# A change to a kernel

A Trainium2 kernel in raw Bass. Each change is traced through the code before it is run; then its result is given, and at the end why.

## The inputs

From the reference program:

~~~python
D_MODEL = 1024
BATCH = 1
SEQ = 1024
DEPTH = 1
CHUNK = 64
N_META = 16
BLOCK = 128
HEAD_DIM = 64
SWA_WINDOW = 128
SWA_WIN_CHUNKS = SWA_WINDOW // CHUNK
SWA_Q_HEADS = 8
SWA_KV_HEADS = 2
SWA_GROUP = SWA_Q_HEADS // SWA_KV_HEADS
SWA_WIDTH = SWA_Q_HEADS * HEAD_DIM
SWA_KV_WIDTH = SWA_KV_HEADS * HEAD_DIM
FOX_HEADS = 8
FOX_WIDTH = FOX_HEADS * HEAD_DIM
RMS_EPS = 1e-6
ATTN_SCALE = HEAD_DIM ** -0.5
NEG_INF = -1e30
IN_SPLITS = (SWA_WIDTH, SWA_KV_WIDTH, SWA_KV_WIDTH, SWA_WIDTH,
             FOX_WIDTH, FOX_WIDTH, FOX_WIDTH, FOX_WIDTH, FOX_HEADS,
             D_MODEL, D_MODEL)
D_IN = sum(IN_SPLITS)
kernel_name = "hybrid_swa_sink_fox_gated_block"
_drawn_inputs = setup_inputs
def setup_inputs(seed: int = 0) -> dict:
    key = jax.random.key(seed)
    ks = jax.random.split(key, 12)
    f32 = jnp.float32
    x = jax.random.normal(ks[0], (BATCH, SEQ, D_MODEL), f32)
    meta_tokens = jax.random.normal(ks[1], (N_META, D_MODEL), f32)
    g_pre = 1.0 + 0.1 * jax.random.normal(ks[2], (DEPTH, D_MODEL), f32)
    w_in = jax.random.normal(ks[3], (DEPTH, D_MODEL, D_IN), f32) * D_MODEL ** -0.5
    b_forget = 3.0 + 0.5 * jax.random.normal(ks[4], (DEPTH, FOX_HEADS), f32)
    b_gate = 0.1 * jax.random.normal(ks[5], (DEPTH, 2, D_MODEL), f32)
    sinks = 0.5 * jax.random.normal(ks[6], (DEPTH, SWA_KV_HEADS, SWA_GROUP), f32)
    w_up_swa = jax.random.normal(ks[7], (DEPTH, SWA_WIDTH, D_MODEL), f32) * SWA_WIDTH ** -0.5
    w_up_fox = jax.random.normal(ks[8], (DEPTH, FOX_WIDTH, D_MODEL), f32) * FOX_WIDTH ** -0.5
    w_out = jax.random.normal(ks[9], (DEPTH, D_MODEL, D_MODEL), f32) * D_MODEL ** -0.5
    g_post = 1.0 + 0.1 * jax.random.normal(ks[10], (DEPTH, D_MODEL), f32)
    return {"x": x, "meta_tokens": meta_tokens, "g_pre": g_pre, "w_in": w_in,
            "b_forget": b_forget, "b_gate": b_gate, "sinks": sinks,
            "w_up_swa": w_up_swa, "w_up_fox": w_up_fox, "w_out": w_out, "g_post": g_post}
def setup_inputs(seed=0):
    import zlib
    import numpy as np
    out = dict(_drawn_inputs(seed))
    spreads = {}
    factors = {}
    for name, (base, spread) in spreads.items():
        noise = np.random.default_rng([zlib.crc32(name.encode()), seed]).standard_normal(out[name].shape)
        drawn = base * np.exp(spread * noise) if base else spread * noise
        out[name] = __import__('jax').numpy.asarray(drawn.astype(out[name].dtype))
    for name, factor in factors.items():
        out[name] = (out[name] * factor).astype(out[name].dtype)
    return out
~~~

## The kernel

This version passes the check below. Parts that the changes do not touch are left out, as marked.

~~~python
from contextlib import ExitStack
import numpy as np
import concourse.bass as bass
from concourse import mybir
F32 = mybir.dt.float32
F32R = mybir.dt.float32r
BF16 = mybir.dt.bfloat16
ALU = mybir.AluOpType
ACT = mybir.ActivationFunctionType
P = 128
D_MODEL = 1024
SEQ = 1024
N_META = 16
LENGTH = SEQ + N_META
HEAD = 64
HEADS = 8
CHUNK = 64
KT = D_MODEL // P
HK = KT // 2
NQ = SEQ // P
NK = NQ + 1
BANK = 512
EPS = 1e-6
SCALE = HEAD ** -0.5
MASK = -1e30
BIG = 3e38
PAIRS = 4
W_SWA = N_META + CHUNK + P
F_LOW = 32
A_ROWS = N_META + CHUNK
HALF = N_META + BANK
COL_QA, COL_KA, COL_VA, COL_ZA = 0, 512, 640, 768
COL_QF, COL_KF, COL_VF, COL_ZF = 1280, 1792, 2304, 2816
COL_FF, COL_GA, COL_GF = 3328, 3336, 4360
TOKENS = [(0, N_META + 2 * P)] + [(N_META + 2 * P * x, 2 * P) for x in range(1, 4)]
PLAIN = [("f", 0), ("ks", 0), ("kf", 0), ("vs", 0), ("vf", 0), ("kf", 1), ("vf", 1), ("kf", 2), ("vf", 2), ("vf", 3),
         ("kf", 3)]
COUPLES = ([(("qf", x), ("qf", x + 1)) for x in (0, 2)] + [(("qs", x), ("qs", x + 1)) for x in (0, 2)]
           + [(("zs", x), ("zs", x + 1)) for x in (0, 2)] + [(("zf", x), ("zf", x + 1)) for x in (0, 2)]
           + [((b, x), (b, x + 1)) for b in ("ga", "gf") for x in (0, 2, 4, 6)])
N_COUPLES = len(COUPLES)
U_RING = 4
V_RING = 4
EARLY_CHUNKS = 12
POOL_GAINS = (3, 4, 6, 7, 8)
SLOTS_A = 4
OPS = 7
PRODUCT_BANKS = 6
SLOTS_B = 6
MAX_BANK, MAX_RING = 6, 2
MAX_START, MAX_PER_HEAD = 13, 11
S_BANKS, MS_BANKS, Y_BANKS, Y_SWA_BANK = (6, 7, 4), (0, 5), (1, 2), 3
S_RING = len(S_BANKS)
PT_RING = 6
PSWA_RING = 2
PROB_RING = 3
FIRST_SLOT = 2
REC_UNITS = ((4, 5, 6, 7, 8), (2, 3, 4, 5, 5))
SECOND_LOADS = ((2, "load_queries", 0), (3, "load_keys", 0), (4, "load_values", 0), (8, "load_z", 0),
                (9, "load_keys", 1), (10, "load_queries", 1), (11, "load_values", 1), (12, "load_z", 1))
NEXT_LOADS = ((1, "load_queries", None), (3, "load_keys", None), (5, "load_values", None), (6, "load_z", None))
UP_BANK = {(0, 0, 0): 6, (0, 0, 1): 7, (1, 0, 0): 4, (1, 0, 1): 3, (0, 1, 0): 1, (0, 1, 1): 0, (1, 1, 0): 5,
           (1, 1, 1): 2}
UP_SLOTS = 3
AGAIN_RING = 3
def steepness(hh):
    return 2.0 ** -hh
# ... lines 68 to 70 left out
    def chunk(e, c):
        kind, j = PLAIN[e]
        st = dict(kind="project", name=PLAIN[e], entry=e, c=c, t0=TOKENS[c][0], w=TOKENS[c][1], k=count["chunk"])
        count["chunk"] += 1
        return st
    def drain(ch):
        st = dict(kind="drain", ch=ch)
        if ch["name"][0] in ("ks", "kf"):
            st["use"] = count["stage"]
            count["stage"] += 2
            st["high"] = count["high"]
            count["high"] += 1
        else:
            count["plain"] += 1
            st["plain"] = count["plain"]
        return st
    def values(e):
        groups = []
        for x, tiles in enumerate((range(0, 4), range(4, 8), range(8, 9))):
            who = ("act", "dve")[count["group"] % 2]
            count[who] += 1
            groups.append(dict(g=count["group"], who=who, n=count[who], tiles=list(tiles), use=count["stage"]))
            count["group"] += 1
            count["stage"] += 1
        return dict(kind="values", entry=e, name=PLAIN[e], groups=groups)
# ... lines 96 to 100 left out
    last = []
# ... lines 102 to 119 left out
        last = now
# ... lines 121 to 157 left out
def products():
    out = []
    for p in range(N_COUPLES + 1):
        if p < N_COUPLES:
            out.append((p, "A11"))
        if p:
            out += [(p - 1, "S4"), (p - 1, "A22")]
        if p < N_COUPLES - 1:
            out += [(p, "S2"), (p, "S1"), (p, "A12"), (p, "S3")]
        elif p == N_COUPLES - 1:
            out += [(p, "A12"), (p, "S2"), (p, "S1"), (p, "S3")]
    return out
def maxima_steps():
    out, n = {}, 0
    for head in range(HEADS):
        start = MAX_START + MAX_PER_HEAD * head
        todo = [(t, x, c0, w, x == len(pieces_of(t)) - 1) for t in range(NQ) for x, (c0, w) in enumerate(pieces_of(t))]
        for y, (t, x, c0, w, last) in enumerate(todo):
            out.setdefault(start + y // 2, []).append(dict(head=head, t=t, x=x, c0=c0, w=w, last=last, n=n,
                                                           final=y == len(todo) - 1))
            n += 1
    return out, n
def pieces_of(t):
    n = t + 1
    k = -(-(N_META + P * n) // BANK)
    per = sorted(n // k + (1 if x < n % k else 0) for x in range(k))
    out, at = [], 0
    for x, c in enumerate(per):
        w = P * c + (N_META if x == 0 else 0)
        out.append((at, w))
        at += w
    return out
def key_tile(q, i):
    r0 = max(BANK * q, P * i - N_META if i else 0)
    w = BANK * (q + 1) - r0
    keys = min(P, LENGTH - P * i)
    shift = r0 - (P * i - N_META)
    masked = min(P - shift, w) if shift < P else 0
    return r0, w, keys, masked, shift
def attention_steps():
    steps = []
    def score(i):
        return item("score", i)
    def trans(i):
        return item("trans", i)
    def item(kind, i):
        return dict(kind=kind, i=i, j=i // NQ, t=i % NQ)
    ITEMS = PAIRS * NQ
# ... lines 206 to 212 left out
        first, last = i == 0, i == 4 * q + 4
# ... lines 214 to 274 left out
    for st in steps:
# ... lines 276 to 302 left out
def build(nc, x, meta_tokens, g_pre, w_in, b_forget, b_gate, sinks, w_up_swa, w_up_fox, w_out, g_post,
# ... lines 304 to 307 left out
    maxima, n_maxima = maxima_steps()
# ... lines 309 to 316 left out
    neg_c_dram = nc.dram_tensor("neg_c_dram", (HEADS, LENGTH), F32).ap()
    kd = nc.dram_tensor("k_dram", (PAIRS + 1, 2, P, LENGTH), F32).ap()
    qd = nc.dram_tensor("q_dram", (2 * PAIRS, 2, P, SEQ), F32).ap()
    vd = nc.dram_tensor("v_dram", (PAIRS + 1, LENGTH, P), F32).ap()
    zd = nc.dram_tensor("z_dram", (2 * PAIRS, P, SEQ), F32).ap()
    gd = nc.dram_tensor("g_dram", (2, KT, P, SEQ), F32).ap()
    max_dram = nc.dram_tensor("max_dram", (HEADS, NQ, P), F32).ap()
    windows = nc.dram_tensor("k_windows", (2, P, NQ, W_SWA), F32).ap()
    with ExitStack() as ctx:
        def sb(name, shape, dt=F32, on=ctx):
            return on.enter_context(nc.sbuf_tensor(name, shape, dt))
        def sem(name):
            return ctx.enter_context(nc.semaphore(name))
        PS = ctx.enter_context(nc.psum_tensor("PS", [P, 8, BANK], F32))
# ... lines 331 to 389 left out
        max_q = sb("max_q", [P, SEQ], F32R, on=ph1)
        max_k = sb("max_k", [P, LENGTH], F32R, on=ph1)
# ... lines 392 to 395 left out
        QA, QB, KA, KB, VF = [None] * 2, [None] * 2, [None] * 2, [None] * 2, [None] * 2
        def query_tiles(n):
            QA[n] = sb(f"QA{n}", [P, 2, SEQ], F32R, on=ph2)
            QB[n] = sb(f"QB{n}", [P, 2, SEQ], F32R, on=ph2)
        def key_tiles(n):
            KA[n] = sb(f"KA{n}", [P, 2, LENGTH], F32R, on=ph2)
            KB[n] = sb(f"KB{n}", [P, 2, LENGTH], F32R, on=ph2)
# ... lines 403 to 445 left out
        def up_tiles(n):
            up_hi[n] = sb(f"up_hi{n}", [P, KT, P], F32R, on=ph3)
            once = ExitStack()
            up_raw[n] = sb(f"up_raw{n}", [P, KT, P], on=once)
            once.close()
            up_lo[n] = sb(f"up_lo{n}", [P, KT, P], F32R, on=ph3)
# ... lines 452 to 459 left out
        ph3.close()
        ident_b = const[:, 0:P]
        causal = const[:, P:2 * P]
        alibi = const[:, 2 * P:]
        def sems(name, n):
            return [sem(f"{name}{i}") for i in range(n)]
        x_loaded = sems("x_loaded", NQ + 1)
        w_loaded = sems("w_loaded", 4)
        const_loaded = sem("const_loaded")
        bf_loaded = sem("bf_loaded")
        g_pre_loaded = sem("g_pre_loaded")
        ident_loaded = sem("ident_loaded")
        neg_c_stored = sem("neg_c_stored")
        staged_a = sems("staged_a", SLOTS_A)
        staged_b = sems("staged_b", SLOTS_B)
        windows_stored = sem("windows_stored")
        dve_chain = sem("dve_chain")
# ... lines 477 to 492 left out
        f_step = sem("f_step")
        f_back = sem("f_back")
        neg_c_ready = sem("neg_c_ready")
        transposed = sem("transposed")
        group_freed = {"act": sem("group_freed_act"), "dve": sem("group_freed_dve")}
        t_val_ready = sem("t_val_ready")
        t_hi_ready = sem("t_hi_ready")
        t_ready = sem("t_ready")
        sums_ready = sem("sums_ready")
        op_hi_ready = sem("op_hi_ready")
        op_ready = sem("op_ready")
        product_done = sem("product_done")
        e1_ready = sem("e1_ready")
        max_loaded = sem("max_loaded")
        max_c_loaded = sem("max_c_loaded")
        max_scored = sem("max_scored")
        max_reduced = sem("max_reduced")
        max_rounded = sem("max_rounded")
        max_turned = sem("max_turned")
        max_copied = sem("max_copied")
        max_stored = sem("max_stored")
        folded = sem("folded")
        consumed = sem("consumed")
        finished = sem("finished")
        halves_cleared = sem("halves_cleared")
        swa_loaded = sem("swa_loaded")
        v_swa_loaded = sem("v_swa_loaded")
        q_swa_loaded = sems("q_swa_loaded", 2)
        fox_first = sems("fox_first", 2)
        fox_loaded = sems("fox_loaded", PAIRS)
        halves_ready = sems("halves_ready", 2)
        z_loaded = sems("z_loaded", 2 * PAIRS)
        ms_filled = sem("ms_filled")
        ms_freed = {"dve": sem("ms_freed_dve"), "act": sem("ms_freed_act")}
# ... lines 527 to 541 left out
        y_split = sem("y_split")
        up_loaded = sems("up_loaded", UP_SLOTS)
        up_hi_ready = sem("up_hi_ready")
        up_ready = sem("up_ready")
        up_done = sem("up_done")
        tanh_loaded = sems("tanh_loaded", 4)
        gated = sem("gated")
        merged = sem("merged")
        m_hi_ready = sem("m_hi_ready")
        m_ready = sem("m_ready")
        wo_loaded = sems("wo_loaded", KT)
        wo_hi_ready = sem("wo_hi_ready")
        wo_ready = sem("wo_ready")
        g_post_loaded = sem("g_post_loaded")
        again_loaded = sems("again_loaded", NQ)
        out_done = sem("out_done")
        out_squared = sem("out_squared")
# ... lines 559 to 564 left out
        def raw_slot(e):
            return (e + 1) % 4
        def plain_slot(e):
            return (e + 1) % 3
        def w_source(slot, kind, j):
            if kind in ("qs", "zs"):
                base = COL_QA if kind == "qs" else COL_ZA
                return [(slot[:, :, g * HEAD:(g + 1) * HEAD],
                         w_v[:, :, base + (j + PAIRS * g) * HEAD:base + (j + PAIRS * g + 1) * HEAD])
                        for g in range(2)]
            if kind == "f":
                return [(slot[:, :, 0:F_LOW], w_v[:, :, COL_FF:COL_FF + F_LOW])]
            base = {"ks": COL_KA, "vs": COL_VA, "qf": COL_QF, "kf": COL_KF, "vf": COL_VF, "zf": COL_ZF,
                    "ga": COL_GA, "gf": COL_GF}[kind] + j * P
            return [(slot, w_v[:, :, base:base + P])]
# ... lines 580 to 589 left out
        for st in steps_a:
# ... lines 591 to 597 left out
        for st in steps_a:
# ... lines 599 to 606 left out
        KS_USES = 16
        def u_part(low, k, t0, w):
            if t0 + w <= HALF:
                return (uA_lo if low else uA_hi)[:, k, t0:t0 + w]
            if k < HK:
                return (uB1_lo if low else uB1_hi)[:, k, t0 - HALF:t0 - HALF + w]
            return (uB2_lo if low else uB2_hi)[:, k - HK, t0 - HALF:t0 - HALF + w]
        def u_group(low, n, half):
            if n <= 4:
                c0, r = (0, N_META) if n == 0 else (N_META + (n - 1) * P, P)
                return (uA_lo if low else uA_hi)[:, HK * half:HK * half + HK, c0:c0 + r]
            c0 = (n - 5) * P
            if half == 0:
                return (uB1_lo if low else uB1_hi)[:, :, c0:c0 + P]
            return (uB2_lo if low else uB2_hi)[:, :, c0:c0 + P]
        def bank4(bank, r):
            return PS[:, bank, :].rearrange("p (k t) -> p k t", k=4)[:, :, 0:r]
        def bank_of(k):
            return U_RING + k % 4
# ... lines 626 to 629 left out
        VALS, TS = 10, 4
        def u_operand(name):
            return {"A11": B11, "S2": [t_hi[1], t_lo[1]], "S1": [t_hi[0], t_lo[0]], "A12": B21,
                    "S3": [t_hi[2], t_lo[2]], "S4": B22, "A22": [t_hi[3], t_lo[3]]}[name]
        def product(p, name):
            return PS[:, at[p, name] % PRODUCT_BANKS, :]
        def op_source(p, name):
            if name[0] == "S":
                return s_sum[:, int(name[1]) - 1]
            slot = raw[:, 2 * (p % 2) + (0 if name[1] == "1" else 1)]
            return slot[:, 0:HK, :] if name[2] == "1" else slot[:, HK:KT, :]
        RESULT = {"A12": (0, 0), "S3": (1, 1), "S4": (0, 1), "A22": (1, 0)}
# ... lines 642 to 672 left out
        N_USES = n_use
        def product_freed(p, name):
            if name == "A11":
                return e1_ready, p + 1
            return folded, fold_n[p, {"S2": "U2", "S1": "U4", "S3": "U3"}.get(name, name)]
        def uses_b(n):
            return [n // SLOTS_B + (1 if s < n % SLOTS_B else 0) for s in range(SLOTS_B)]
        Q_USES = 4 * 4 * 2
        Z_USES = Q_USES + 4 * 4
        def freed_by(r):
            return (consumed, r["consumed"]) if r["kind"][0] == "g" else (finished, r["finished"])
        def q_column(kind, j):
            return q_scale[:, j:j + 1] if kind == "qs" else q_scale[:, PAIRS:PAIRS + 1]
        unit_of = {x: u for u, x in enumerate(units)}
        Q0, Q1 = slice(0, HEAD), slice(HEAD, P)
        PER = len(units) // PAIRS
        def ms_wait(engine, n):
            if n >= 2:
                who, v = ms_uses[n - 2]
                engine.wait_ge(ms_freed[who], v)
        fin_n = {}
        for st in steps_c:
            if st["kind"] == "fin":
                fin_n[st["j"], st["q"]] = len(fin_n) + 1
        Y_SPLITS = sum(1 for st in steps_c if st["kind"] == "split_y")
        SWA_SPLITS = 1 + max(st["n"] for st in steps_c if st["kind"] == "split_y" and st["s"] < PAIRS)
        FOX_LOADS, FIRST_LOADS = 12, 11
        MAX_LOADS = 4
        ITEMS = PAIRS * NQ
        CONST_LOADS = 4
        ALL_CLEARED = 17
        T_ORDER = (0, 2, 1, 3)
# ... lines 705 to 707 left out
        for st in steps_a:
# ... lines 709 to 721 left out
        for st in steps_c:
# ... lines 723 to 733 left out
        def stage_a_free(engine, n):
            if n >= SLOTS_A:
                engine.wait_ge(staged_a[n % SLOTS_A], 16 * (n // SLOTS_A))
        def stage_b_free(engine, n):
            if n >= SLOTS_B:
                engine.wait_ge(staged_b[n % SLOTS_B], 16 * (n // SLOTS_B))
        def stage_a_stored(engine, n):
            for s in range(SLOTS_A):
                engine.wait_ge(staged_a[s], 16 * sum(1 for x in range(n) if x % SLOTS_A == s))
        def stage_b_stored(engine, n):
            for s, v in enumerate(uses_b(n)):
                engine.wait_ge(staged_b[s], 16 * v)
        def prep_waits(engine, i):
            p, name = prods[i]
            if i < OPS - 1:
                engine.wait_ge(chunk_done, last_chunk[8 + i // 2] + 1)
            elif i >= OPS:
                engine.wait_ge(product_done, i - OPS + 1)
            if name[0] == "S":
                engine.wait_ge(sums_ready, 4 * p + {"S1": 1, "S2": 2, "S3": 3, "S4": 4}[name])
            else:
                engine.wait_ge(*couple_target[p, 0 if name[1] == "1" else 1])
        def store_halves(queue, n, who, before):
            for x in range(2):
                cols = slice(x * BANK, (x + 1) * BANK)
                queue.wait_ge(result_ready[who], before + x + 1)
                queue.dma_start(out_v[n][:, cols], result[:, n % 2, cols]).then_inc(out_stored[n % 2], 16)
        def natural(n):
            return PS[:, 2 * (n % 4):2 * (n % 4) + 2, :].rearrange("p a b -> p (a b)")
        def load_queries_fox(queue, j, done, t0, t1, ready=None):
# ... lines 764 to 772 left out
            for h, row in enumerate((HEAD, 0)):
                queue.dma_start(QB[n][row:row + 1, h, cols].bitcast(F32),
                                max_dram[2 * j + h, t0:t1].rearrange("(o t) q -> o (t q)", o=1)).then_inc(done, 16)
        def load_keys_fox(queue, j, done, c0, c1):
            n, cols = j % 2, slice(c0, c1)
            k_hi, k_lo = (kd[1 + j, x][:, cols] for x in range(2))
            for half, src in ((Q0, k_hi), (Q1, k_lo)):
                queue.dma_start(KA[n][half, :, cols].bitcast(F32),
                                src.rearrange("(g r) t -> r g t", g=2)).then_inc(done, 16)
            for h, half in enumerate((Q0, Q1)):
                queue.dma_start(KB[n][half, h, cols].bitcast(F32), k_hi[half]).then_inc(done, 16)
        def load_values(queue, j, done, i0, i1):
            n = j % 2
            queue.dma_start(VF[n][:, i0:min(i1, NQ), :], vd[1 + j, P * i0:min(P * i1, SEQ)].rearrange(
                "(i p) d -> p i d", p=P)).then_inc(done, 16)
            if i1 == NK:
                queue.dma_start(VF[n][0:N_META, NQ, :], vd[1 + j, SEQ:LENGTH]).then_inc(done, 16)
        @block.sync
        def _(sp):
            def load_const(dst, src):
                sp.dma_start(dst, src).then_inc(const_loaded, 16)
            def load_w(e):
                if e >= 4:
                    sp.wait_ge(w_ready, e - 3)
                kind, j = PLAIN[e]
                for dst, src in w_source(raw[:, raw_slot(e)], kind, j):
                    sp.dma_start(dst, src).then_inc(w_loaded[raw_slot(e)], 16)
            def load_couple(p):
                if p < 2:
                    sp.wait_ge(w_ready, 9 + 2 * p)
                else:
                    sp.wait_ge(op_ready, at[p - 2, "A22"] + 1)
                    sp.wait_ge(sums_ready, 4 * (p - 1))
                for x, (kind, j) in enumerate(COUPLES[p]):
                    s = 2 * (p % 2) + x
                    for dst, src in w_source(raw[:, s], kind, j):
                        sp.dma_start(dst, src).then_inc(w_loaded[s], 16)
            def load_x(n):
                if n == 0:
                    sp.dma_start(x_all[0:N_META, 0, :], meta_tokens).then_inc(x_loaded[0], 16)
                else:
                    sp.dma_start(x_all[:, n, :], x_v[n - 1]).then_inc(x_loaded[n], 16)
            def load_queries(j, half):
                cols = slice(half * BANK, (half + 1) * BANK)
                q_hi, q_lo = (qd[j, x].rearrange("(g r) t -> r g t", g=2)[:, :, cols] for x in range(2))
                sp.dma_start(QAs[Q0, :, cols].bitcast(F32), q_hi).then_inc(q_swa_loaded[half], 16)
                sp.dma_start(QAs[Q1, :, cols].bitcast(F32), q_hi).then_inc(q_swa_loaded[half], 16)
                sp.dma_start(QBs[Q0, :, cols].bitcast(F32), q_lo).then_inc(q_swa_loaded[half], 16)
            def load_maxima(head):
                if head:
                    sp.wait_ge(max_scored, n_maxima // HEADS * head)
                    sp.wait_ge(max_reduced, n_maxima // HEADS * head)
                else:
                    stage_b_stored(sp, 8)
                    sp.wait_ge(transposed, count_a["group"])
                if head == HEADS // 2:
                    stage_b_stored(sp, 16)
                j, half = head // 2, (Q0, Q1)[head % 2]
                for part in (Q0, Q1):
                    sp.dma_start(max_q[part].bitcast(F32), qd[PAIRS + j, 0][half]).then_inc(max_loaded, 16)
                for x, part in enumerate((Q0, Q1)):
                    sp.dma_start(max_k[part].bitcast(F32), kd[1 + j, x][half]).then_inc(max_loaded, 16)
                sp.dma_start(max_c[:, :], neg_c_dram[head:head + 1, :].to_broadcast([P, LENGTH])
                             ).then_inc(max_c_loaded, 16)
            def load_up(d):
                if d >= UP_SLOTS:
                    sp.wait_ge(up_done, max(up_number[d - UP_SLOTS, b, c] for b in range(2) for c in range(2)) + 1)
                cols = slice(d * P, (d + 1) * P)
                slot = up_raw[d % UP_SLOTS]
                for g in range(2):
                    sp.dma_start(slot[g * HEAD:(g + 1) * HEAD, 0:PAIRS, :],
                                 wus_v[g][:, :, cols]).then_inc(up_loaded[d % UP_SLOTS], 16)
                sp.dma_start(slot[:, PAIRS:KT, :], wuf_v[:, :, cols]).then_inc(up_loaded[d % UP_SLOTS], 16)
            def load_tanh(m):
                if m >= 4:
                    sp.wait_ge(m_ready, m - 3)
                d, c = m // 2, m % 2
                sp.dma_start(tanh_g[:, m % 4, :, :], gd[:, d, :, c * BANK:(c + 1) * BANK].rearrange("b p t -> p b t")
                             ).then_inc(tanh_loaded[m % 4], 16)
            with nc.allow_non_contiguous_dma(reason="small constants"):
# ... lines 853 to 863 left out
                load_const(const[:, :], const_in.bitcast(BF16)[:, 0:2 * P + W_SWA])
                load_const(sink[:, :], sinks.rearrange("o g h -> o (g h)").to_broadcast([P, HEADS]))
                for b in range(2):
                    load_const(half_bg[:, b, :], b_gate[0, b].rearrange("(k p) -> p k", p=P))
                load_w(3)
                for st in steps_a:
                    if st["kind"] == "split_w" and 1 <= st["entry"] < len(PLAIN) - 3:
                        load_w(st["entry"] + 3)
                    elif st["kind"] == "load_couple":
# ... lines 873 to 876 left out
                    elif st["kind"] == "drain" and "use" in st:
                        ch = st["ch"]
                        kind, j = ch["name"]
                        for x in range(2):
                            n = st["use"] + x
                            sp.wait_ge(low_ready, st["high"] + 1)
                            sp.dma_start(kd[0 if kind == "ks" else 1 + j, x][:, ch["t0"]:ch["t0"] + ch["w"]],
                                         stage_a[:, n % SLOTS_A, 0:ch["w"]].bitcast(F32)
                                         ).then_inc(staged_a[n % SLOTS_A], 16)
# ... lines 886 to 889 left out
                            n, tiles = g["use"], g["tiles"]
# ... lines 891 to 898 left out
                max_loads = {MAX_START - 3: 0}
                for head in range(1, HEADS):
                    max_loads[MAX_START + MAX_PER_HEAD * (head - 1) + 7] = head
                couples_at = {}
                for p in range(2, N_COUPLES):
                    couples_at.setdefault(max(0, at[p - 2, "A22"] - OPS + 1), []).append(p)
                for i, (p, name) in enumerate(prods):
                    if i in max_loads:
                        load_maxima(max_loads[i])
                    for x in couples_at.get(i, []):
                        load_couple(x)
                    if i == 12:
                        stage_a_stored(sp, count_a["stage"])
                        for x in range(2):
                            src = kd[0, x]
                            real = src[:, N_META:].rearrange("p (n w) -> p n w", n=NQ)
                            meta = src[:, 0:N_META].rearrange("p (o w) -> p o w", o=1).to_broadcast(
# ... lines 916 to 932 left out
                            sp.dma_start(q[0][:, cols], stage_b[:, s, :].bitcast(F32)).then_inc(staged_b[s], 16)
                            s = (r["use"] + 1) % SLOTS_B
                            dst = q[1][:, cols]
                        elif kind[0] == "z":
                            dst = zd[j + (0 if kind == "zs" else PAIRS)][:, cols]
                        else:
                            dst = gd[0 if kind == "ga" else 1, j][:, cols]
                        sp.dma_start(dst, stage_b[:, s, :].bitcast(F32)).then_inc(staged_b[s], 16)
                    if i - 1 in turns:
                        j = turns[i - 1]
                        sp.wait_ge(max_copied, j + 1)
                        sp.dma_start(max_dram[2 * j:2 * j + 2].rearrange("h t q -> (h t) q"),
                                     max_rows[:, j % 2, :]).then_inc(max_stored, 16)
                    if i == MAX_START + MAX_PER_HEAD * (HEADS - 1) + 7:
                        sp.wait_ge(max_reduced, n_maxima)
                        sp.wait_ge(max_scored, n_maxima)
                        sp.wait_ge(windows_stored, 16 * 8)
                        for x, rows_ in enumerate((Q0, Q1)):
                            sp.dma_start(kk_s[rows_].bitcast(F32), windows[x].rearrange(
                                "(g r) t w -> r g t w", g=2)).then_inc(swa_loaded, 16)
                    elif (p, name) == (N_COUPLES - 2, "S4"):
                        stage_b_stored(sp, Q_USES)
                        sp.wait_ge(op_ready, len(prods))
                        load_queries(0, 0)
                    elif (p, name) == (N_COUPLES - 1, "S2"):
                        sp.wait_ge(product_done, i + 1)
                        load_values(sp, 0, fox_first[0], 0, 5)
                    elif (p, name) == (N_COUPLES - 1, "S1"):
                        sp.wait_ge(product_done, i + 1)
                        sp.wait_ge(max_stored, 16 * PAIRS)
                        load_queries_fox(sp, 0, fox_first[0], 0, 4, (halves_ready[0], 2))
# ... lines 964 to 972 left out
                def load_z(j, slots):
                    for slot in slots:
                        sp.dma_start(y[:, slot, :], zd[slot]).then_inc(z_loaded[slot], 16)
                stage_b_stored(sp, N_USES)
                sp.wait_ge(product_done, len(prods))
                sp.wait_ge(consumed, consumed_n)
                sp.dma_start(y[:, 0, :], zd[0]).then_inc(z_loaded[0], 16)
# ... lines 980 to 982 left out
                for st in steps_c:
# ... lines 984 to 1010 left out
                    elif kind == "score" and st["t"] % 4 == 3 and st["j"] + 1 < PAIRS:
                        sp.wait_ge(ms_filled, st["ms"] + 1)
                        load_queries(st["j"] + 1, st["t"] // 4)
                sp.wait_ge(tile_done, 2 * len(units))
                sp.wait_ge(ms_filled, den_ms[2 * PAIRS - 2] + 1)
                load_tanh(0)
# ... lines 1017 to 1039 left out
            def prep_low(i):
                p, name = prods[i]
                pool.wait_ge(op_hi_ready, i + 1)
                nc.gpsimd.tensor_tensor(ops[:, i % OPS, 1], op_source(p, name), ops[:, i % OPS, 0].bitcast(F32),
                                        ALU.subtract).then_inc(op_ready, 1)
            def split_up(d, half):
                s, k = d % UP_SLOTS, slice(half * PAIRS, (half + 1) * PAIRS)
                pool.wait_ge(up_hi_ready, 2 * d + half + 1)
                nc.gpsimd.tensor_tensor(up_lo[s][:, k, :], up_raw[s][:, k, :], up_hi[s][:, k, :].bitcast(F32),
                                        ALU.subtract).then_inc(up_ready, 1)
# ... lines 1050 to 1131 left out
            def prep_high(i):
                p, name = prods[i]
                prep_waits(act, i)
                nc.scalar.activation(ops[:, i % OPS, 0], op_source(p, name), ACT.Copy).then_inc(op_hi_ready, 1)
            def split_up(d, half):
                s, k = d % UP_SLOTS, slice(half * PAIRS, (half + 1) * PAIRS)
                act.wait_ge(up_loaded[s], 48 * (d // UP_SLOTS + 1))
                nc.scalar.activation(up_hi[s][:, k, :], up_raw[s][:, k, :], ACT.Copy).then_inc(up_hi_ready, 1)
            def store(n):
                act.wait_ge(result_ready["pool"], n + 1)
                act.dma_start(out_v[n], result[:, n % 2, :]).then_inc(out_stored[n % 2], 16)
# ... lines 1143 to 1194 left out
                            n, w = g["use"], P * len(g["tiles"])
# ... lines 1196 to 1330 left out
        def _(dve):
            chain = [0]
            def link(ins):
                chain[0] += 1
                ins.then_inc(dve_chain, 1)
                dve.wait_ge(dve_chain, chain[0])
            def root(base, n):
                b, h, t = (stat[:, base + x, n:n + 1] for x in (1, 2, 3))
                link(nc.vector.reciprocal(t, h))
                link(nc.vector.scalar_tensor_tensor(out=t, in0=t, scalar=b, in1=h, op0=ALU.mult, op1=ALU.add))
                return nc.vector.reciprocal(t, t)
# ... lines 1342 to 1366 left out
            for st in steps_a:
# ... lines 1368 to 1423 left out
                            n, w = g["use"], P * len(g["tiles"])
# ... lines 1425 to 1451 left out
                elif kind == "t_val":
# ... lines 1453 to 1460 left out
                    if t == 3:
                        dve.wait_ge(t_val_ready, 3)
                    first, op, second, last = {
                        (0, 0): (B12[0], ALU.subtract, B11[0], False), (0, 1): (v, ALU.add, B12[1], False),
                        (0, 2): (v, ALU.subtract, B11[1], True),
                        (2, 0): (B22[0], ALU.subtract, B12[0], False), (2, 1): (v, ALU.add, B22[1], False),
                        (2, 2): (v, ALU.subtract, B12[1], True),
                        (1, 0): (t_val[2][:, :, :], ALU.add, B11[0], False), (1, 1): (v, ALU.add, B11[1], True),
                        (3, 0): (B21[0], ALU.subtract, t_val[1][:, :, :], False), (3, 1): (v, ALU.add, B21[1], True)}[t, x]
                    a, b = (z.bitcast(F32) if z.dtype == F32R else z for z in (first, second))
                    ins = nc.vector.tensor_tensor(v, a, b, op)
                    if last:
                        ins.then_inc(t_val_ready, 1)
                    else:
                        link(ins)
                elif kind == "t_lo":
                    t = st["t"]
                    dve.wait_ge(t_hi_ready, TS)
                    nc.vector.tensor_tensor(t_lo[t][:, :, :], t_val[t][:, :, :], t_hi[t][:, :, :].bitcast(F32),
                                            ALU.subtract).then_inc(t_ready, 1)
                elif kind == "sums":
                    for part in range(4):
                        weight_sums(st["p"], part)
            def reduce_maxima(i):
                for st in maxima.get(i, []):
                    head, t, x, w, n = st["head"], st["t"], st["x"], st["w"], st["n"]
                    j, g = head // 2, head % 2
                    if t == 0:
                        dve.wait_ge(max_c_loaded, 16 * (head + 1))
                        if j >= 2:
                            dve.wait_ge(max_rounded, j - 1)
                    dve.wait_ge(max_scored, n + 1)
                    if x:
                        dve.wait_ge(max_reduced, n)
                    elif n >= 2:
                        dve.wait_ge(max_reduced, n - 1)
                    dst = neg_max_fox[:, j % 2, g, t:t + 1] if st["last"] else piece_max[:, n % 3:n % 3 + 1]
                    nc.vector.tensor_tensor_reduce(junk[:, n % 2, 0:w], PS[:, MAX_BANK + n % MAX_RING, 0:w],
                                                   max_c[:, st["c0"]:st["c0"] + w], -1.0,
                                                   piece_max[:, (n - 1) % 3:(n - 1) % 3 + 1] if x else BIG,
                                                   ALU.add, ALU.min, dst).then_inc(max_reduced, 1)
                    if st["final"] and g:
                        dve.wait_ge(max_reduced, n + 1)
                        if j >= 2:
                            dve.wait_ge(max_turned, j - 1)
                        nc.vector.tensor_copy(neg_max_r[:, j % 2, :],
                                              neg_max_fox[:, j % 2].rearrange("p g t -> p (g t)")
                                              ).then_inc(max_rounded, 1)
            for part in range(4):
                weight_sums(1, part)
            for i, (p, name) in enumerate(prods):
                if p == N_COUPLES - 1 and name in ("S2", "S3"):
                    dve.wait_ge(product_done, i)
                    for h, part in ((0, Q1), (1, Q0)):
                        if name == "S3":
                            nc.vector.memset(QB[0][part, h, :].bitcast(F32), 0.0).then_inc(halves_ready[0], 1)
                        else:
                            nc.vector.memset(KB[0][part, h, :].bitcast(F32), 1.0).then_inc(halves_cleared, 1)
                elif (p, name) == (N_COUPLES - 1, "S1"):
                    dve.wait_ge(op_ready, len(prods))
                    nc.vector.memset(QBs[Q1].bitcast(F32), 0.0).then_inc(halves_cleared, 1)
                elif (p, name) == (N_COUPLES - 1, "S4"):
                    dve.wait_ge(product_done, i)
                    for h, part in ((0, Q1), (1, Q0)):
                        nc.vector.memset(QB[1][part, h, :].bitcast(F32), 0.0).then_inc(halves_ready[1], 1)
                if name == "S2":
# ... lines 1527 to 1533 left out
                elif name == "S3":
                    dve.wait_ge(folded, fold_n[p, "U2"])
                    dve.wait_ge(product_done, i + 1)
                    nc.vector.tensor_tensor(u3[:, :], u2[:, :], product(p, name), ALU.add).then_inc(folded, 1)
                r = results.get(i)
                if r:
                    if r["before"]:
# ... lines 1541 to 1574 left out
            for st in steps_c:
                kind = st["kind"]
                if kind == "load_values" and (st["j"], st["part"]) == (1, 0):
                    dve.wait_ge(product_done, len(prods))
                    for h, part in ((0, Q1), (1, Q0)):
                        nc.vector.memset(KB[1][part, h, :].bitcast(F32), 1.0).then_inc(halves_cleared, 1)
# ... lines 1581 to 1725 left out
        def _(pe):
            def three(dst, hi_w, lo_w, hi, lo, first, last):
                pe.matmul(dst, hi_w, hi, start=first, stop=False)
                pe.matmul(dst, hi_w, lo, start=False, stop=False)
                return pe.matmul(dst, lo_w, hi, start=False, stop=last)
            def free_bank_of(g):
                if g < V_RING:
                    pe.wait_ge(u_ready, 2 * NK)
                else:
                    pe.wait_ge(*group_owner[g - V_RING])
            pe.wait_ge(ident_loaded, 16)
            for st in steps_a:
# ... lines 1738 to 1773 left out
                elif kind == "values":
                    pe.wait_ge(*drained[last_chunk[st["entry"]]])
                    for g in st["groups"]:
                        free_bank_of(g["g"])
                        for x, i in enumerate(g["tiles"]):
                            r = min(P, LENGTH - P * i)
                            ins = pe.transpose(PS[0:r, g["g"] % V_RING, x * P:(x + 1) * P], v_t[:, P * i:P * i + r],
                                               ident[:, :])
                        ins.then_inc(transposed, 1)
                elif kind == "columns":
                    pe.wait_ge(neg_c_ready, 1)
                    free_bank_of(st["g"])
                    for i in range(NK):
                        r = min(P, LENGTH - P * i)
                        ins = pe.transpose(PS[0:r, st["g"] % V_RING, i * HEADS:(i + 1) * HEADS],
                                           neg_c_rows[:, P * i:P * i + r], ident[0:HEADS, 0:HEADS])
                    ins.then_inc(transposed, 1)
            def denominators(st):
                f, k = 2 * st["j"] + st["q"], st["ms"]
                for h in range(2):
                    pe.wait_ge(*acc_free[2 * unit_of[st["j"], st["q"], 4 * st["q"] + 4] + h])
                ms_wait(pe, k)
                for h in range(2):
                    ins = pe.matmul(PS[h * HEAD:(h + 1) * HEAD, MS_BANKS[k % 2], :], ones[:, :],
                                    acc[:, f % 2, h, :], start=True, stop=True)
                ins.then_inc(ms_filled, 1)
            for i, (p, name) in enumerate(prods):
# ... lines 1801 to 1806 left out
                elif i == 4:
                    pe.wait_ge(chunk_drained, count_a["plain"])
                    pe.wait_ge(low_ready, count_a["high"])
                elif i >= PRODUCT_BANKS:
                    pe.wait_ge(*product_freed(*prods[i - PRODUCT_BANKS]))
                hi, lo = u_operand(name)
                for k in range(HK):
                    ins = three(product(p, name), ops[:, i % OPS, 0, k, :], ops[:, i % OPS, 1, k, :], hi[:, k, :],
                                lo[:, k, :], k == 0, k == HK - 1)
                ins.then_inc(product_done, 1)
                if i in turns:
                    j = turns[i]
                    pe.wait_ge(max_rounded, j + 1)
                    pe.transpose(PS[0:2 * NQ, MAX_BANK, 0:P], neg_max_r[:, j % 2, :].bitcast(F32),
                                 ident[:, :]).then_inc(max_turned, 1)
                for st in maxima.get(i, []):
                    head, t, n, w, c0 = st["head"], st["t"], st["n"], st["w"], st["c0"]
                    if t == 0:
                        pe.wait_ge(max_loaded, 16 * MAX_LOADS * (head + 1))
                        if head and head % 2 == 0:
                            pe.wait_ge(max_copied, head // 2)
                    if n >= MAX_RING:
                        pe.wait_ge(max_reduced, n - MAX_RING + 1)
                    bank = PS[:, MAX_BANK + n % MAX_RING, :]
                    ins = pe.matmul(bank[:, 0:w], max_q[:, t * P:(t + 1) * P], max_k[:, c0:c0 + w], start=True,
                                    stop=not st["last"])
                    if st["last"]:
                        ins = pe.matmul(bank[:, w - P:w], ident_b, causal, start=False, stop=True)
                    ins.then_inc(max_scored, 1)
            for st in steps_c:
                kind = st["kind"]
                if kind == "score":
                    i, j, t, k = st["i"], st["j"], st["t"], st["ms"]
                    tok = slice(t * P, (t + 1) * P)
                    if i == 0:
                        pe.wait_ge(swa_loaded, 16 * 2)
                        pe.wait_ge(halves_cleared, 3)
                        pe.wait_ge(folded, n_fold)
                    pe.wait_ge(q_swa_loaded[t // 4], 48 * (j + 1))
                    ms_wait(pe, k)
                    bank = PS[:, MS_BANKS[k % 2], :]
                    for g in range(2):
                        dst = bank[:, g * W_SWA:(g + 1) * W_SWA]
                        pe.matmul(dst, QAs[:, g, tok], kk_s[:, g, t, :], start=True, stop=False)
                        ins = pe.matmul(dst, QBs[:, g, tok], kk_s[:, g, t, :], start=False, stop=True)
                    ins.then_inc(ms_filled, 1)
                elif kind == "tile":
# ... lines 1854 to 1857 left out
                    if u == 0:
                        pe.wait_ge(max_reduced, n_maxima)
                        pe.wait_ge(max_copied, PAIRS)
                        pe.wait_ge(folded, fold_n[N_COUPLES - 1, "A12"])
# ... lines 1862 to 1869 left out
                    for h in range(2):
                        x = 2 * u + h
                        dst = PS[0:keys, S_BANKS[x % S_RING], 0:w]
                        if x >= S_RING:
                            pe.wait_ge(fox_exp, x - S_RING + 1)
                        pe.matmul(dst, KA[n][:, h, kk], QA[n][:, h, tok], start=True, stop=False)
                        ins = pe.matmul(dst, KB[n][:, h, kk], QB[n][:, h, tok], start=False, stop=not masked)
                        if not masked:
                            ins.then_inc(tile_done, 1)
                    if masked:
                        for h in range(2):
                            pe.matmul(PS[0:keys, S_BANKS[(2 * u + h) % S_RING], 0:masked], causal[:, 0:keys],
                                      ident_b[:, shift:shift + masked], start=False, stop=True).then_inc(tile_done, 1)
                elif kind == "values":
                    j, q, i, u = st["j"], st["q"], st["i"], st["u"]
# ... lines 1885 to 1929 left out
            for st in steps_d:
                kind = st["kind"]
                if kind == "up":
# ... lines 1933 to 1938 left out
                    if d < 2:
                        pe.wait_ge(fox_exp, 2 * len(units))
                        pe.wait_ge(swa_y, ITEMS)
                        pe.wait_ge(y_split, (SWA_SPLITS, Y_SPLITS - 1 + c)[b])
# ... lines 1943 to 1975 left out
_INS = ["x", "meta_tokens", "g_pre", "w_in", "b_forget", "b_gate", "sinks", "w_up_swa", "w_up_fox", "w_out",
        "g_post"]
def constants():
    def bf16_bits(a):
        return (np.ascontiguousarray(a, np.float32).view(np.uint32) >> 16).astype(np.uint16)
# ... lines 1981 to 1983 left out
    causal = np.where(c <= a, 0.0, MASK)
# ... lines 1985 to 1995 left out
def kernel(**inputs):
# ... lines 1997 to 2002 left out
    for name, a in data.items():
        arrays[f"in_{name}_dram"] = a
        args.append(nc.dram_tensor(f"in_{name}_dram", a.shape, mybir.dt.from_np(a.dtype), kind="ExternalInput").ap())
    args.append(nc.dram_tensor("out_dram", (1, SEQ, D_MODEL), F32, kind="ExternalOutput").ap())
# ... lines 2007 to 2009 left out
~~~

## The check

Each version is built for the chip and then run in the instruction-level simulator with its race detector on. The run must end, and the outputs must be finite and agree with the reference within bounds. A version can fail by a data race, a semaphore race, a deadlock, NaN or inf, wrong values, a read of memory that it has not written, or a refusal by the build. The simulator fills memory that was never written with NaN and refuses most reads of bytes that still belong to an earlier tile.

## Change 1, to the kernel above

~~~diff
--- before.py
+++ after.py
@@ -505,7 +505,7 @@
         e1_ready = sem("e1_ready")
         max_loaded = sem("max_loaded")
         max_c_loaded = sem("max_c_loaded")
-        max_scored = sem("max_scored")
+        max_scored = sems("max_scored", 2)
         max_reduced = sem("max_reduced")
         max_rounded = sem("max_rounded")
         max_turned = sem("max_turned")
@@ -820,7 +820,8 @@
                 sp.dma_start(QBs[Q0, :, cols].bitcast(F32), q_lo).then_inc(q_swa_loaded[half], 16)
             def load_maxima(head):
                 if head:
-                    sp.wait_ge(max_scored, n_maxima // HEADS * head)
+                    for x in range(2):
+                        sp.wait_ge(max_scored[x], n_maxima // HEADS * head // 2)
                     sp.wait_ge(max_reduced, n_maxima // HEADS * head)
                 else:
                     stage_b_stored(sp, 8)
@@ -830,8 +831,8 @@
                 j, half = head // 2, (Q0, Q1)[head % 2]
                 for part in (Q0, Q1):
                     sp.dma_start(max_q[part].bitcast(F32), qd[PAIRS + j, 0][half]).then_inc(max_loaded, 16)
-                for x, part in enumerate((Q0, Q1)):
-                    sp.dma_start(max_k[part].bitcast(F32), kd[1 + j, x][half]).then_inc(max_loaded, 16)
+                for part in (Q0, Q1):
+                    sp.dma_start(max_k[part].bitcast(F32), kd[1 + j, 0][half]).then_inc(max_loaded, 16)
                 sp.dma_start(max_c[:, :], neg_c_dram[head:head + 1, :].to_broadcast([P, LENGTH])
                              ).then_inc(max_c_loaded, 16)
             def load_up(d):
@@ -945,7 +946,8 @@
                                      max_rows[:, j % 2, :]).then_inc(max_stored, 16)
                     if i == MAX_START + MAX_PER_HEAD * (HEADS - 1) + 7:
                         sp.wait_ge(max_reduced, n_maxima)
-                        sp.wait_ge(max_scored, n_maxima)
+                        for x in range(2):
+                            sp.wait_ge(max_scored[x], n_maxima // 2)
                         sp.wait_ge(windows_stored, 16 * 8)
                         for x, rows_ in enumerate((Q0, Q1)):
                             sp.dma_start(kk_s[rows_].bitcast(F32), windows[x].rearrange(
@@ -1489,7 +1491,7 @@
                         dve.wait_ge(max_c_loaded, 16 * (head + 1))
                         if j >= 2:
                             dve.wait_ge(max_rounded, j - 1)
-                    dve.wait_ge(max_scored, n + 1)
+                    dve.wait_ge(max_scored[n % 2], n // 2 + 1)
                     if x:
                         dve.wait_ge(max_reduced, n)
                     elif n >= 2:
@@ -1819,20 +1821,25 @@
                     pe.wait_ge(max_rounded, j + 1)
                     pe.transpose(PS[0:2 * NQ, MAX_BANK, 0:P], neg_max_r[:, j % 2, :].bitcast(F32),
                                  ident[:, :]).then_inc(max_turned, 1)
-                for st in maxima.get(i, []):
+                pieces = maxima.get(i, [])
+                for y, st in enumerate(pieces):
                     head, t, n, w, c0 = st["head"], st["t"], st["n"], st["w"], st["c0"]
                     if t == 0:
                         pe.wait_ge(max_loaded, 16 * MAX_LOADS * (head + 1))
                         if head and head % 2 == 0:
                             pe.wait_ge(max_copied, head // 2)
-                    if n >= MAX_RING:
-                        pe.wait_ge(max_reduced, n - MAX_RING + 1)
-                    bank = PS[:, MAX_BANK + n % MAX_RING, :]
-                    ins = pe.matmul(bank[:, 0:w], max_q[:, t * P:(t + 1) * P], max_k[:, c0:c0 + w], start=True,
-                                    stop=not st["last"])
+                    if n >= MAX_RING and not y:
+                        pe.wait_ge(max_reduced, n - MAX_RING + len(pieces))
+                    part = (Q0, Q1)[n % 2]
+                    ins = pe.matmul(PS[:, MAX_BANK + n % MAX_RING, 0:w], max_q[part, t * P:(t + 1) * P],
+                                    max_k[part, c0:c0 + w], start=True, stop=not st["last"])
+                    if not st["last"]:
+                        ins.then_inc(max_scored[n % 2], 1)
+                for st in pieces:
                     if st["last"]:
-                        ins = pe.matmul(bank[:, w - P:w], ident_b, causal, start=False, stop=True)
-                    ins.then_inc(max_scored, 1)
+                        w = st["w"]
+                        pe.matmul(PS[:, MAX_BANK + st["n"] % MAX_RING, w - P:w], ident_b, causal, start=False,
+                                  stop=True).then_inc(max_scored[st["n"] % 2], 1)
             for st in steps_c:
                 kind = st["kind"]
                 if kind == "score":
~~~

### Trace

1. The hunks in order.
 - `max_scored` becomes two semaphores.
 - `load_maxima`: the reload wait becomes two waits at `n_maxima // HEADS * head // 2`.
 - `load_maxima`: both halves of `max_k` now come from `kd[1 + j, 0]`.
 - The wait before the `kk_s` load becomes two waits at `n_maxima // 2`.
 - DVE waits on `max_scored[n % 2]` for `n // 2 + 1`.
 - PE: pieces of one step are issued together, each contracting over 64 partitions (`part`), with one wait on `max_reduced` per step. The causal matmuls come after, and the increments are split by parity. Banks 6 and 7 are touched.

2. Piece counts. `pieces_of(t)` needs ceil((16 + 128(t+1))/512) pieces.
 - t=0,1,2 (144, 272, 400 columns) give 1 each; t=3..6 (528 to 912) give 2 each; t=7 (1040) gives 3. That is 3 + 8 + 3 = 14 per head, so `n_maxima` = 112.
 - With `start + y // 2` a head fills 7 steps of exactly 2 pieces: steps 13..19 for head 0, 24..30 for head 1, 90..96 for head 7. No two heads share a step.
 - 14 is even, so each step holds an even n, then n+1, and `len(pieces)` is always 2.
 - Widths reach 400 at most (t=7 is 272, 384, 384), inside one bank of 512.

3. Do the semaphore values match? Piece n is the (n//2 + 1)-th of its parity.
 - n=0 waits `max_scored[0]` at 1; n=1 waits `[1]` at 1; n=57 waits `[1]` at 29; n=111 waits `[1]` at 56.
 - A not-last piece increments on its own matmul, a last piece only on its causal matmul, so each piece gives exactly one increment.
 - The reload wait is 14*head//2 = 7*head, for example 7 for head 1 and 49 for head 7. The final wait is 56 on both. All are reachable and exact.

4. Can different increments meet a wait? In step 15 (y=4, t=3 x=1, last; y=5, t=4 x=0, not last), `[1]` may rise before `[0]`, because piece 5 increments first. On a single counter this would confuse DVE, but with two counters it cannot. Within one parity, piece n+2 is issued only after `max_reduced` reached n+2, so DVE has already passed its wait for piece n. The SP waits at 7*head precede the loads that the next head's pieces need. The semaphore values are therefore ordered.

5. Is the bank reuse covered by a single wait per step? At even n the code has `pe.wait_ge(max_reduced, n - MAX_RING + len(pieces))`, which is n. For n=2 that is 2, so pieces 0 and 1 are both reduced and banks 6 and 7 are both free. For n=56 it is 56, and for n=110 it is 110. Step 13 has n=0, so the wait is skipped there; piece 1 also skips it, through `not y`, and bank 7 was never used by a maximum before. Its prior user in the earlier phase lies behind the `u_ready` and group waits in left-out lines; the old piece 1 had no wait either, since 1 < 2, so the access order for bank 7 keeps its earlier basis: the loads of head 0 wait on `transposed` and `stage_b_stored(sp, 8)`.

6. Could the earlier wait deadlock? The old code demanded `max_reduced >= n` before the second matmul of the same step; the new one demands it before the first. DVE reduces n-1 using only `max_scored` of pieces up to n-1, already issued in the previous step. At a head's start, `max_loaded` itself needs `max_reduced >= 14*head`, which equals n. Nothing that DVE waits for before piece n-1 comes from piece n or its step. No cycle appears.

7. Accumulation groups. In step 13 the order is: matmul 0 with start into bank 6, matmul 1 with start into bank 7, causal 0 into bank 6 without start, causal 1 into bank 7. The Trainium skill's PSUM page says a start clears written bits of its own 2 KiB bank only, so matmul 1 leaves bank 6's bits alone. The causal columns `w-P:w` lie inside 0:w and add. In step 19, piece 12 (t=7 x=1) has no causal and piece 13 has one at columns 256:384 of bank 7. The causal loop takes its own `w` and `st["n"]`, so no stale variable enters.

8. Row tiles. Even n uses partitions 0..63 and bank 6; odd n uses 64..127 and bank 7. The PSUM page says different row tiles must not write one bank at once. The two concurrent matmuls are in different banks. Does causal 1 (all 128 rows) collide in bank 7 with matmul 1 (rows 64..127)? The causal matmul occupies the very rows that matmul 1 uses, so they are not disjoint tiles of one tiling mode, and the Trainium skill's TensorE page states that matmuls start and complete in program order. The same holds for bank 6. The products around them use 128 rows and banks 0..5. The `max_turned` transpose uses bank 6 with 128 rows, after `max_rounded` and before the next head's pieces, which wait on `max_copied`.

9. Operand legality. `max_q[part, t*P:(t+1)*P]` and `max_k[part, c0:c0+w]` both start at partition 0 or both at 64, are F32R of 64 rows, and write 128 output partitions. Start partition 64 is among the positions listed for row tiling. The kinds match and `MAX_LOADS` of 4 still equals two q loads plus two k loads, waited at 64*(head+1).

10. Reload of `max_q` and `max_k`. Piece 12 increments `[0]` directly. Piece 13 increments `[1]` on its causal, which completes after matmul 13. Earlier pieces are covered by `max_reduced`. SP waits for all of them before overwriting. `kd[1 + j, 0]` was already read by the former x=0 load at the same place, so its bytes have the same stored-before-read basis, and both halves now hold them.

11. Do the values survive? Before, one 128-row contraction gave q_hi·k_hi + q_hi·k_lo. Now each piece gives q_hi·k_hi once, from either half, since `max_q` holds the same q_hi twice. There is no doubling or omission beyond k_lo. The result feeds `neg_max_fox`, is rounded into `neg_max_r`, stored to `max_dram`, and enters the fox scores through a row of `QB` against ones in `KB`. It is a per-query shift of every key's exponent, and the denominators from `acc` sum the same exponentials, so it cancels. The q_lo terms were already missing from it. A small shift error cannot overflow. The sinks belong to the windowed heads; no printed line ties them to this maximum.

12. Other users of `max_scored`. Every printed use is converted. Uses in left-out lines cannot be judged. One more semaphore is small growth.

13. Weighing. Counts, banks, accumulation and numerics close. The riskiest new access is the full-height causal matmul into bank 7 right after the 64-row matmul at partitions 64..127, with one increment standing for both; it is closed by overlapping rows and in-order completion on TensorE. A smaller doubt remains about how strictly a checker treats a tile starting at 64 against one starting at 0. The forecast is a pass.

Verdict before the run: it passes the check (chance of passing: 80 in 100).

### Result

The version passed the check. It also gave the right result on a Trainium2 chip.

## Why change 1 passed

A near version failed with a data race:

~~~text
PsumBankConflict: PSUM bank conflict (core 0): DVE READ(PS) and the earlier PE WRITE(PS) both use PSUM bank 6, partitions 0-31, and nothing orders them: the earlier instruction is PE instruction #1337 and engine DVE is only synchronized with PE instructions through #1336.
Prior Instruction I-6918 :  PE Matmult out=[dt.float32@PS_set+3344:[[4096, 128], [1, 128]]] in=[dt.bfloat16@const_set+128:[[464, 128], [1, 128]], dt.bfloat16@const_set:[[464, 128], [1, 128]]] start_tensor_calc=False stop_tensor_calc=True tile_size=(128, 128) tile_position=(0, 0)  update:S[max_scored]++1
[cut]
~~~

From that version to this one:

~~~diff
--- before.py
+++ after.py
@@ -506,5 +506,5 @@
         max_loaded = sem("max_loaded")
         max_c_loaded = sem("max_c_loaded")
-        max_scored = sem("max_scored")
+        max_scored = sems("max_scored", 2)
         max_reduced = sem("max_reduced")
         max_rounded = sem("max_rounded")
@@ -821,5 +821,6 @@
             def load_maxima(head):
                 if head:
-                    sp.wait_ge(max_scored, n_maxima // HEADS * head)
+                    for x in range(2):
+                        sp.wait_ge(max_scored[x], n_maxima // HEADS * head // 2)
                     sp.wait_ge(max_reduced, n_maxima // HEADS * head)
                 else:
@@ -946,5 +947,6 @@
                     if i == MAX_START + MAX_PER_HEAD * (HEADS - 1) + 7:
                         sp.wait_ge(max_reduced, n_maxima)
-                        sp.wait_ge(max_scored, n_maxima)
+                        for x in range(2):
+                            sp.wait_ge(max_scored[x], n_maxima // 2)
                         sp.wait_ge(windows_stored, 16 * 8)
                         for x, rows_ in enumerate((Q0, Q1)):
@@ -1490,5 +1492,5 @@
                         if j >= 2:
                             dve.wait_ge(max_rounded, j - 1)
-                    dve.wait_ge(max_scored, n + 1)
+                    dve.wait_ge(max_scored[n % 2], n // 2 + 1)
                     if x:
                         dve.wait_ge(max_reduced, n)
@@ -1833,10 +1835,10 @@
                                     max_k[part, c0:c0 + w], start=True, stop=not st["last"])
                     if not st["last"]:
-                        ins.then_inc(max_scored, 1)
+                        ins.then_inc(max_scored[n % 2], 1)
                 for st in pieces:
                     if st["last"]:
                         w = st["w"]
                         pe.matmul(PS[:, MAX_BANK + st["n"] % MAX_RING, w - P:w], ident_b, causal, start=False,
-                                  stop=True).then_inc(max_scored, 1)
+                                  stop=True).then_inc(max_scored[st["n"] % 2], 1)
             for st in steps_c:
                 kind = st["kind"]
~~~

PE now issues both 64-row matmuls of a step before either causal matmul. In the step with pieces 2 and 3, piece 2 (t=2, last, bank 6) increments only on its causal matmul. Piece 3 (t=3, x=0, not last) increments on its own matmul, which comes earlier.

With the near version's single `max_scored`, pieces 0 and 1 gave 2 and piece 3 gave 3. DVE's `dve.wait_ge(max_scored, n + 1)` for piece 2 therefore passed at 3, before the causal write. The message fits: PE #1337 writes PS+3344, which is 6·512 + 272. So w - P = 272 and w = 400, the width of piece 2, and DVE is ordered only through #1336. Piece 2 of head 0 is the likely pair, since the message prints no piece number.

Here `max_scored[n % 2]` follows the bank. Each piece gives one increment, and `dve.wait_ge(max_scored[n % 2], n // 2 + 1)` for n=2 asks `[0]` for 2, which only piece 2's causal matmul supplies. The deciding rule comes from the code and the message: the counted increment must not come before the last write of the piece being read. The halved contraction holds because each half carries q_hi·k_hi once, and the maximum only shifts the exponent.

The trace in hindsight. The forecast was right. Step 4 decided it: "On a single counter this would confuse DVE, but with two counters it cannot", with step 3's counts.

Step 2 is false where it says "Widths reach 400 at most". t=6 has 7 tiles split 3 and 4, giving 400 and 512, so the maximum is 512, exactly one bank.

Step 4 is false for odd n: "issued only after `max_reduced` reached n+2". Piece 3 follows the wait at 2, which is n+1 for n=1; DVE has still passed.

Step 5 names the wrong waits for bank 7's earlier use: `free_bank_of` guards only banks 0 to 3 (`g % V_RING`), while `bank_of` puts `U_RING + k % 4` in banks 4 to 7, and PE waits on `chunk_drained` and `low_ready` at `i == 4`, before the first maximum. The uses of `bank_of` are in left-out lines. The simulator pass settles the checker's view of the tiles starting at 64; the chip run gave the right result.

To carry over. When a reordering on TensorE moves some pieces' final write behind another piece's increment, list the increments in issue order and check that the value each reader waits for cannot be reached before its own piece's last write.
